# A change to a kernel

A Trainium2 kernel in raw Bass. Each change is traced through the code before it is run; then its result is given, and at the end why.

## The inputs

From the reference program:

~~~python
D_MODEL = 1024
BATCH = 1
SEQ = 512
DEPTH = 2
HEAD_DIM = 64
GROUP_HEADS = 4
GROUP_WIDTH = GROUP_HEADS * HEAD_DIM
N_GROUPS = 4
MIX_WIDTH = N_GROUPS * GROUP_WIDTH
BLOCK = 128
NEG_INF = -1e30
FOX_H = GROUP_HEADS
FOX_BIAS_INIT = 3.0
MLA_H = GROUP_HEADS
MLA_Q_RANK = D_MODEL // 4
MLA_KV_RANK = D_MODEL // 8
MLA_NOPE = HEAD_DIM
MLA_ROPE = HEAD_DIM // 2
MLA_V = HEAD_DIM
ROPE_THETA = 10000.0
SB_H = GROUP_HEADS
SWA_H = GROUP_HEADS
SWA_KV_H = 2
WINDOW = 128
D_FF = ((8 * D_MODEL + 767) // 768) * 256
ALPHA = (2.0 * DEPTH) ** 0.25
BETA = (8.0 * DEPTH) ** -0.25
SPLIT_SIZES = (
    FOX_H * HEAD_DIM, FOX_H * HEAD_DIM, FOX_H * HEAD_DIM, FOX_H,
    MLA_Q_RANK, MLA_KV_RANK, MLA_ROPE,
    SB_H * HEAD_DIM, SB_H * HEAD_DIM, SB_H * HEAD_DIM,
    SWA_H * HEAD_DIM, SWA_KV_H * HEAD_DIM, SWA_KV_H * HEAD_DIM,
)
IN_WIDTH = sum(SPLIT_SIZES)
MIX_WIDTH_2 = D_MODEL
DA_WIDTH = MIX_WIDTH_2 // 2
SC_WIDTH = MIX_WIDTH_2 // 4
DA_HEAD_DIM = 64
Q_BLOCK = 128
def setup_inputs(seed=0):
    out = dict(first_inputs(seed))
    for name, value in second_inputs(seed + 1).items():
        if name != "x":
            out[name + "_2"] = value
    return out
def setup_inputs(seed=0):
    import zlib
    import numpy as np
    out = dict(_drawn_inputs(seed))
    spreads = {}
    factors = {'fox_b_f': 26.392,
     'mla_g_q': 8.0,
     'mla_g_kv': 4.183,
     'swa_sinks': 3.68,
     'mix_g': 2.832,
     'ffn1_norm_2': 4.28,
     'lam_k1_2': 5.857,
     'lam_k2_2': 8.0,
     'subln_gain_2': 20.45,
     'lru_conv_b_2': 13.626,
     'lru_ba_2': 170.939,
     'lru_bx_2': 64.0,
     'ffn2_norm_2': 6.345,
     'final_norm_2': 21.102,
     'mix_norm_2': 3.077,
     'lru_wa_2': 3.109}
    for name, (base, spread) in spreads.items():
        noise = np.random.default_rng([zlib.crc32(name.encode()), seed]).standard_normal(out[name].shape)
        drawn = base * np.exp(spread * noise) if base else spread * noise
        out[name] = __import__('jax').numpy.asarray(drawn.astype(out[name].dtype))
    for name, factor in factors.items():
        out[name] = (out[name] * factor).astype(out[name].dtype)
    return out
~~~

## The kernel

This version passes the check below. Parts that the changes do not touch are left out, as marked.

~~~python
from contextlib import ExitStack, contextmanager
import math
import numpy as np
import concourse.bass as bass
from concourse import mybir
F32 = mybir.dt.float32
F32R = mybir.dt.float32r
ALU = mybir.AluOpType
ACT = mybir.ActivationFunctionType
AX = mybir.AxisListType
P = 128
D = 1024
S = 512
DEPTH = 2
HD = 64
DC = D // P
# ... lines 17 to 22 left out
BUCKETS = 32
SLOTS = 4
UNIT = 8 * P
# ... lines 26 to 32 stand in the diff
N1 = 48
C2 = dict(ffn1=0, mix=8, ffn2=16, sc_w=24, lru_w=30, lru_b=38, ba=40, bx=42, lam=44, subln=46,
          final=47, lq1=55, lk1=56, lq2=57, lk2=58)
N2 = 59
UV_TILES = ((0, 1), (2,), (3,))
LAYERS = ("layer1", "layer2")
# ... lines 39 to 41 left out
LN_HALVED = dict(ln1=DC - 2, ln2=DC - 1)
LN_LAG = 3
LN_SOURCE = dict(ln1=("wo",), ln2=("ffn", "down"))
def ln_parts(tag):
    first = LN_HALVED[tag]
    return [(c, None) for c in range(first)] + [(c, s) for s in range(2) for c in range(first, DC)]
def ln_key(tag, c, s, *name):
    return (*(name or LN_SOURCE[tag]), c) + (() if c < LN_HALVED[tag] else (s,))
# ... lines 50 to 54 left out
GROUP_ITEMS = 2 * TT
# ... lines 56 to 69 left out
def diff_filler_chunks(n):
    for key, begin, end in DIFF_FILLERS:
        if begin <= n < end:
            at = [DC * k // (end - begin) for k in range(end - begin + 1)]
# ... lines 74 to 76 left out
    return next((key for key, _, end in DIFF_FILLERS if end == n), None)
# ... lines 78 to 88 left out
def filler_chunks(n):
    for key, begin, end in FILLERS:
        if begin <= n < end:
            at = [DC * k // (end - begin) for k in range(end - begin + 1)]
# ... lines 93 to 95 left out
    return next((key for key, _, end in FILLERS if end == n), None)
def group_at(n, behind):
    g, at = divmod(n - GROUP_ITEMS - behind, GROUP_ITEMS)
    return GROUPS[g] if at == 0 and 0 <= g < len(GROUPS) - 1 else None
def t5_parts(bank):
    out = []
    for m in range(8):
        lo, hi = max(m * T5W, bank * S), min((m + 1) * T5W, (bank + 1) * S)
# ... lines 104 to 106 left out
class Counts:
# ... lines 108 to 118 left out
    def within(self, layer, l):
        kept, self.lap = self.lap, (layer, l)
        yield
        self.lap = kept
# ... lines 123 to 133 left out
    def __init__(self, counts, sem, name, credit=0):
        self.counts, self.sem, self.name, self.credit = counts, sem, name, credit
# ... lines 136 to 143 left out
        for key in mine:
# ... lines 145 to 147 left out
        self.counts.found[self.name] = self.events
# ... lines 149 to 152 left out
        if self.here(key) in known:
            return self.here(key)
        return key if key in known else next(k for k in ((layer, DEPTH - 1, key) for layer in LAYERS) if k in known)
    def done(self, key, n=1):
        key = self.here(key)
        assert key not in self.events, (self.name, key)
        self.total += n
        self.events[key] = [self.total, {}]
        self.open[-1].append(key)
        self.counts.found[self.name] = self.events
        return self.sem, n
    def number(self, key, rounds=None):
# ... lines 165 to 172 left out
    def after(self, key, rounds=None):
        return self.sem, self.number(key, rounds)
# ... lines 175 to 187 left out
def build(nc, t, known):
    counts = Counts(known)
    loop = counts.loop
    with ExitStack() as ctx:
# ... lines 192 to 196 left out
        counts.signals = []
        def signal(name, credit=0):
            s = Signal(counts, ctx.enter_context(nc.semaphore(name)), name, credit)
            counts.signals.append(s)
            return s
        resid = sb("resid", [P, DC, S])
# ... lines 203 to 205 left out
        ident = sb("ident", [P, P])
# ... lines 207 to 209 left out
        ones = sb("ones", [P, P])
# ... lines 211 to 213 left out
        small = sb("small", [P, 128])
# ... lines 215 to 218 left out
        ln_shift, ln_sum, ln_squares, ln_square = overlay(
# ... lines 220 to 222 left out
        _, t5_lo = overlay(("factor_kept", [P, S], F32), ("t5_lo", [P, 8, 256], F32R))
        sb("place_of_factors", [P, 5 * S])
        work = sb("work", [P, 4, S])
        xn_hi, xn_lo = overlay(("xn_hi", [P, DC, S], F32R), ("xn_lo", [P, DC, S], F32R))
# ... lines 227 to 235 left out
        _, probs, probs_t = overlay(("kept_through_attention", [P, 30, S], F32), ("probs", [P, 8, S], F32),
# ... lines 237 to 243 left out
        _, da_k, mix_hi_late, da_v, _, sc_c, factor_squared, lru_x, lru_g, xr, gate_r, _, _, mix_lo_heads = overlay(
# ... lines 245 to 260 left out
        bank_s = [ctx.enter_context(nc.psum_tensor(f"bank_s{i}", [P, S], F32)) for i in range(4)]
        stat_bank = bank_s[3]
# ... lines 263 to 282 left out
        w_used = signal("w_used", SLOTS)
        sums = signal("sums")
# ... lines 285 to 289 left out
        squared = signal("squared")
        rooted = signal("rooted")
        affine = signal("affine")
        gated = signal("gated")
        act_step = signal("act_step")
        v_read = signal("v_read", 2)
        end_read = signal("end_read")
        x_lo = signal("x_lo")
        value = signal("value")
# ... lines 299 to 304 stand in the diff
        product = signal("product")
        dve_step = signal("dve_step")
        def row_bank(h):
# ... lines 308 to 314 left out
        def _(sp):
            for c in range(0, DC, 2):
                sp.dma_start(resid[:, c, :], t["x"][:, c, :]).then_inc(*x_in[c].done("x", 16))
            with loop(sp, "stream", UNITS // SLOTS) as i:
                for u in range(SLOTS):
                    sp.wait_ge(*w_split.before(("unit", u)))
                    sp.dma_start(raw[:, u, :], t["w_stream"][i, u]
                                 ).then_inc(*raw_in[u].done("unit", 16))
            for c in range(0, DC, 2):
                sp.wait_ge(*scaled.after(("final", c + 1)))
                sp.dma_start(t["out"][:, c:c + 2, :], resid[:, c:c + 2, :]).then_inc(*out_done.done(("out", c), 16))
            sp.wait_ge(*out_done.after(("out", DC - 2)))
        @block.gpsimd
        def _(pool):
            pool.sem_inc(w_split.sem, SLOTS)
            pool.memset(zero[:, :], 0.0).then_inc(*fills.done("zero"))
            pool.memset(ones[:, :], 1.0).then_inc(*fills.done("ones"))
            pool.wait_ge(*fills.after("ones"))
            with loop(pool, "stream", UNITS // SLOTS):
                for u in range(SLOTS):
                    pool.wait_ge(*raw_in[u].after("unit"))
                    pool.wait_ge(w_used.sem, w_split.before(("unit", u))[1])
                    pool.tensor_tensor(zero[:, 1:2], zero[:, 0:1], zero[:, 0:1], ALU.add)
                    pool.tensor_copy(w_hi[:, u, :], raw[:, u, :]).then_inc(*hi_split.done(("unit", u)))
                    pool.wait_ge(*hi_split.after(("unit", u)))
                    pool.tensor_tensor(w_lo[:, u, :], raw[:, u, :], w_hi[:, u, :].bitcast(F32),
                                       ALU.subtract).then_inc(*w_split.done(("unit", u)))
        @block.tensor
        def _(pe):
            def a_bank(key):
# ... lines 345 to 352 left out
            def unit(key):
                pe.wait_ge(w_split.sem, w_used.number(key))
                return w_used.slot(key, SLOTS)
            def mm3(out, lhs_hi, lhs_lo, rhs_hi, rhs_lo, first, last):
                pe.matmul(out, lhs_hi, rhs_hi, start=first, stop=False)
                pe.matmul(out, lhs_hi, rhs_lo, start=False, stop=False)
# ... lines 359 to 370 stand in the diff
                return lambda c: x_lo.after((tag, c))
            def project_rows(tag, n_units, cols):
                per = DC // n_units
                banks = [a_bank((tag, 0)), v_bank((tag, 1)), a_bank((tag, 2)), v_bank((tag, 3))]
                for n in range(n_units):
                    u = unit((tag, "unit", n))
# ... lines 377 to 384 left out
                    mm.then_inc(*w_used.done((tag, "unit", n)))
# ... lines 386 to 390 left out
            def spread(tag, groups=1, diagonal=diag):
                for g in range(groups):
                    pe.wait_ge(*diag_ready.after((tag, g)))
                    pe.matmul(bank_s[g][:, :], ones[:, :], diagonal[:, g * TT:(g + 1) * TT, :], start=True, stop=True
                              ).then_inc(*sums.done((tag, "spread", g)))
            def square_sums(tag, wait=None, source=work[:, 2, :]):
                pe.wait_ge(*(wait or added.after((tag, DC - 1))))
                token_sums((tag, "sum"), source)
            def early_sums(tag, ready, source):
                pe.wait_ge(*ready)
                token_sums((tag, "sum"), source, 0, a_bank(tag))
            def ln_shift_sum(tag):
                pe.wait_ge(*added.after((tag, "first")))
# ... lines 404 to 426 stand in the diff
                banks = [v_bank(("wo", 0)), None, out_in_scores]
                def chunks(c, ks):
                    u = w_used.slot(("wo", c), SLOTS)
                    for k in ks:
                        if c == 0:
                            pe.wait_ge(*x_lo.after(("mixnorm", k)))
                        mm = mm3(banks[c][:, :], *w_tile(u, k), xn_hi[:, k, :], xn_lo[:, k, :], k == 0, k == DC - 1)
# ... lines 434 to 464 left out
            def project_halves(pairs, wait, lag, stats=None, spread_factors=None):
                units, banks = {}, {}
                for s, cut in enumerate(HALVES):
                    for n in range(DC + lag):
                        for p, pair in enumerate(pairs):
# ... lines 470 to 472 left out
                            if p == 0:
                                pe.wait_ge(*wait(c, s))
                            for key, bank in pair:
                                if key not in units:
                                    units[key], banks[key] = unit(key), bank(key)
                                mm = mm3(banks[key][:, cut], *w_tile(units[key], c), xn_hi[:, c, cut], xn_lo[:, c, cut],
                                         c == 0, c == DC - 1)
                                if s == 1 and c == DC - 1:
# ... lines 481 to 487 stand in the diff
                    halves = HALVES if norm and c == DC - 1 else (slice(0, S),)
                    for s, cut in enumerate(halves):
                        key = (tag, "down", c, s) if len(halves) > 1 else (tag, "down", c)
                        b = v_bank(key)
                        for f in range(FC):
# ... lines 493 to 500 left out
                            mm = mm3(b[:, cut], *w_tile(u, i % 8), h_hi[:, f, cut], h_lo[:, f, cut], f == 0, f == FC - 1)
                            if i % 8 == 7 and s == len(halves) - 1:
# ... lines 503 to 511 stand in the diff
            def ffn_rest(tag, done=1):
                with loop(pe, tag, FC // 2 - done):
                    for k in range(2):
# ... lines 515 to 537 stand in the diff
            def late_half(tag, layer, l):
                def stats():
                    with counts.within(layer, l):
                        ln_stats(tag, 1)
                def spread_factors():
                    with counts.within(layer, l):
# ... lines 544 to 592 left out
            def swa_scores(pair, i):
                lo, n, cut = max(i - 1, 0) * P, (i + 1) * P, slice(i * P, (i + 1) * P)
# ... lines 595 to 604 left out
            def sv_chunks(tile, chunks):
                first = w_used.slot(("sv", "unit", 0), SLOTS)
# ... lines 607 to 675 left out
            def diff():
                def scores(item):
                    h, i = item
                    n, cut = (i + 1) * P, slice(i * P, (i + 1) * P)
                    lo = max(i - 1, 0) * P
# ... lines 681 to 730 left out
                ready = {0: a_read.after(("v2", 2)), 1: v_read.after(("k2", 1)), 2: v_read.after(("k2", 2)),
# ... lines 732 to 831 left out
            for l in counts.laps("layer2"):
# ... lines 833 to 847 left out
                for c in range(2):
                    pe.wait_ge(*lru_in.after("lru_w"))
                    pe.wait_ge(*dve_step.after(("xr", c)))
                    for m, name in enumerate("ri"):
                        b = a_bank(("gate", name, c))
                        pe.matmul(b[:, :], lru_w[:, 2 * m + c, :], xr[:, c, :], start=True, stop=True
                                  ).then_inc(*sums.done(("gate", name, c)))
                project(("scc", 1), v_bank)
                for n in range(2):
                    project(("scx", n), v_bank)
# ... lines 858 to 867 stand in the diff
                pe.wait_ge(*dve_step.after("t5_lo"))
                diff()
                ffn("ffn2", is_split("rms3"), ("rms3", None))
            square_sums("final", added.after(("next", DC - 1)))
            spread("final")
        @block.scalar
        def _(act):
            def a_bank(key):
                return bank_a[a_read.slot(key, 2)]
            def split_hi(tag, c, source, dest=xn_hi):
                act.activation(dest[:, c, :], source, ACT.Copy).then_inc(*x_hi.done((tag, c)))
            def split_hi_half(tag, c, s, source):
                act.activation(xn_hi[:, c, HALVES[s]], source, ACT.Copy).then_inc(*x_hi.done((tag, c, s)))
            def square(key, source, out):
                act.activation(out, source, ACT.Square).then_inc(*squared.done(key))
# ... lines 883 to 886 left out
            def copy_bank(key, ready, out, rows=slice(0, P), n=S, func=ACT.Copy, **kw):
                act.wait_ge(*ready.after(key))
                act.activation(out, a_bank(key)[rows, 0:n], func, **kw).then_inc(*a_read.done(key))
            def apply_norm(tag, groups, per, dest):
                for c in range(groups * per):
                    last = c % per == per - 1
                    act.wait_ge(*(scaled if last else value).after((tag, c)))
# ... lines 894 to 898 left out
            def keep_sums(key, g):
                act.wait_ge(*sums.after((key, "sum")))
                act.activation(small[:, g * TT:(g + 1) * TT], a_bank(key)[:, 0:TT], ACT.Copy).then_inc(*a_read.done(key))
            def gained(tag, column, ready):
                for c in range(DC):
                    ready(c)
                    act.activation(xn_hi[:, c, :], resid[:, c, :], ACT.Copy, scale=par2[:, column + c:column + c + 1]
                                   ).then_inc(*x_hi.done((tag, c)))
                    if c >= 2:
                        act.wait_ge(*added.after((tag, max(c - 2, 1))))
                    square((tag, c), resid[:, c, :], work[:, c % 2, :])
            def norm_ln(tag, columns, last=False):
# ... lines 911 to 923 stand in the diff
                        gain, bias = par1[:, g + c:g + c + 1], par1[:, b + c:b + c + 1]
                        hi_gain, hi_bias = (small[:, 64 + c:65 + c], small[:, 72 + c:73 + c]) if last else (gain, bias)
                        act.wait_ge(*scaled.after((tag, c, s)))
                        act.activation(xn_hi[:, c, cut], resid[:, c, cut], ACT.Identity, scale=hi_gain, bias=hi_bias
                                       ).then_inc(*x_hi.done((tag, c, s)))
                        act.activation(resid[:, c, cut], resid[:, c, cut], ACT.Identity, scale=gain, bias=bias
                                       ).then_inc(*affine.done((tag, c, s)))
                        if c in at:
                            at[c]()
                act.activation(small[:, 30:31], ones[:, 0:1], ACT.Sqrt).then_inc(*act_step.done((tag, "root_table")))
# ... lines 934 to 943 left out
                act.wait_ge(*affine.after((tag, DC - 1, 1)))
            def ffn(tag):
# ... lines 946 to 952 left out
                for k in range(2):
                    hidden(k, slice(k, k + 1), "gate0", "up0", "h0")
                with loop(act, tag, FC // 2 - 1) as i:
                    for k in range(2):
                        hidden(k, bass.ds(i * 2 + (2 + k), 1), "gate", "up", "h")
            def ffn_scaled(tag, stats, done=1):
# ... lines 959 to 966 stand in the diff
                    if done == 1 or gate != "gate0":
                        leave_bank(key)
# ... lines 969 to 971 left out
                    act.activation(h_hi[:, at, :], work[:, 2 + k:3 + k, :], ACT.Copy).then_inc(*x_hi.done((tag, h, k)))
# ... lines 973 to 993 left out
            def keep_pair(m):
                tag, p, i = item_at(m)
                lo, n = first_block(tag, i), i + 1 - first_block(tag, i)
# ... lines 997 to 1003 left out
            def stick_item(n):
                tag, p, i = item_at(n)
                w = (i + 1) * P
                for k, h in enumerate(PAIRS["stick"][p]):
# ... lines 1008 to 1012 left out
                    if item_at(n - 2)[0] == "stick":
                        _, q, j = item_at(n - 2)
# ... lines 1015 to 1078 left out
            for l in counts.laps("layer1"):
# ... lines 1080 to 1107 left out
                for h in range(4):
                    for r, part in ((0, 2), (64, 3)):
                        ins = act.activation(aug_q[r:r + 4, h, :], work[0:4, part, :], ACT.Copy, scale=ident[0:4, h:h + 1])
                ins.then_inc(*act_step.done("aug"))
# ... lines 1112 to 1115 left out
                for n, tiles in enumerate(UV_TILES):
                    k = len(tiles)
                    act.wait_ge(*(sums.after(("uv", n)) if n < 2 else w_used.after("ukv")))
                    act.activation(mla_v[:, tiles[0]:tiles[0] + k, :],
                                   a_bank(("uv", n))[:, 0:k * 256].rearrange("p (t c) -> p t c", t=k),
                                   ACT.Copy).then_inc(*a_read.done(("uv", n)))
# ... lines 1122 to 1126 left out
                mix_hi_of(3)
                norm_ln("ln1", ("ln1_g", "ln1_b"))
                ffn("ffn")
# ... lines 1130 to 1135 stand in the diff
                square(("first", c), resid[:, c, :], ln_square[:, c % 2, :])
            for l in counts.laps("layer2"):
                ffn_scaled("ffn1", "rms1", 1 if l else 2)
                gained("rms2", C2["mix"], lambda c: act.wait_ge(*v_read.after(("ffn1", "down", c))))
# ... lines 1140 to 1149 left out
                act.activation(t5_hi[:, :, :], t5, ACT.Copy).then_inc(*act_step.done("t5_hi"))
# ... lines 1151 to 1153 left out
                act.activation(small[:, 98:100], small[:, 96:98], ACT.Exp, scale=-1.0).then_inc(*act_step.done("lam_exp"))
                act.wait_ge(*sums.after("lam_sums"))
                act.activation(small[:, 66:68], stat_bank[:, 8:10], ACT.Exp).then_inc(*act_step.done("lam_sums"))
# ... lines 1157 to 1222 left out
        def _(dve):
# ... lines 1224 to 1232 left out
            def split_lo_half(tag, c, s):
                dve.wait_ge(*x_hi.after((tag, c, s)))
                dve.tensor_tensor(xn_lo[:, c, HALVES[s]], resid[:, c, HALVES[s]], xn_hi[:, c, HALVES[s]].bitcast(F32),
                                  ALU.subtract).then_inc(*x_lo.done((tag, c, s)))
            def diagonals(tag, groups, column, diagonal=diag):
                for g in range(groups):
                    for tile in range(TT):
                        j = g * TT + tile
                        ins = dve.tensor_scalar(diagonal[:, j, :], ident[:, :], small[:, column + j:column + j + 1],
# ... lines 1242 to 1253 left out
            def apply_norm(tag, groups, per, source, par, hi, lo):
                total = groups * per
                for c in range(total + 1):
                    if c < total:
                        g, last = c // per, c % per == per - 1
# ... lines 1259 to 1292 left out
            def norm_ln(tag, ready, last=False):
# ... lines 1294 to 1298 left out
                def evict(c, s):
                    cut = ln_cut(s)
                    dve.wait_ge(*ready(c, s))
                    dve.wait_ge(*dve_step.after((tag, "base", c)))
                    dve.tensor_tensor(resid[:, c, cut], resid[:, c, cut], out_bank(c, s)[:, cut], ALU.add
                                      ).then_inc(*v_read.done(ln_key(tag, c, s)))
                def add_sum(c, s):
                    cut = ln_cut(s)
                    dve.wait_ge(*v_read.after(ln_key(tag, c, s)))
                    if c > 3:
                        dve.wait_ge(*added.after(ln_key(tag, c - 1, s, tag, "sum")))
                    dve.tensor_tensor(ln_sum[:, cut], (resid[:, 2, :] if c == 3 else ln_sum[:, :])[:, cut],
                                      resid[:, c, cut], ALU.add).then_inc(*added.done(ln_key(tag, c, s, tag, "sum")))
                def add_square(c, s):
                    cut = ln_cut(s)
                    dve.wait_ge(*squared.after(ln_key(tag, c, s, tag)))
                    if c > 1:
                        dve.wait_ge(*added.after(ln_key(tag, c - 1, s, tag, "squares")))
                    dve.tensor_tensor(ln_squares[:, cut], (ln_square[:, 0, :] if c == 1 else ln_squares[:, :])[:, cut],
                                      ln_square[:, c % 2, cut], ALU.add
                                      ).then_inc(*added.done(ln_key(tag, c, s, tag, "squares")))
                def factors(s):
                    mean, square, less, var, root, rstd, offset = (small[:, 16 * s + n:16 * s + n + 2]
                                                                   for n in (0, 2, 4, 6, 8, 10, 12))
                    dve.wait_ge(*sums.after((tag, "stats", s)))
                    step(dve.tensor_scalar(mean, bank_s[0][:, 4 * s:4 * s + 2], 1.0 / D, None, ALU.mult), (tag, "mean", s))
                    dve.tensor_scalar(square, bank_s[0][:, 4 * s + 2:4 * s + 4], 1.0 / D, 1e-5, ALU.mult, ALU.add
                                      ).then_inc(*dve_step.done((tag, "square", s)))
                    step(dve.scalar_tensor_tensor(out=less, in0=mean, scalar=-1.0, in1=mean, op0=ALU.mult, op1=ALU.mult),
                         (tag, "less", s))
                    dve.tensor_tensor(var, square, less, ALU.add).then_inc(*dve_step.done((tag, "var", s)))
                    dve.wait_ge(*rooted.after((tag, s)))
# ... lines 1331 to 1342 stand in the diff
                                             scalar=col(par2, C2, "ffn1", c), in1=xn_hi[:, c, HALVES[s]].bitcast(F32),
                                             op0=ALU.mult, op1=ALU.subtract).then_inc(*x_lo.done((tag, c, s)))
# ... lines 1345 to 1351 stand in the diff
                        if 1 <= n <= DC:
                            if n == 1:
                                dve.wait_ge(*sums.after((tag, "offset", s)))
# ... lines 1355 to 1363 stand in the diff
                    dve.tensor_tensor(small[:, 64:72], par1[:, C1["ln2_g"]:C1["ln2_g"] + DC],
                                      par2[:, C2["ffn1"]:C2["ffn1"] + DC], ALU.mult)
                    dve.tensor_tensor(small[:, 72:80], par1[:, C1["ln2_b"]:C1["ln2_b"] + DC],
                                      par2[:, C2["ffn1"]:C2["ffn1"] + DC], ALU.mult).then_inc(*dve_step.done((tag, "gained")))
                for c in range(2):
                    dve.wait_ge(*ready(c, None))
                    dve.scalar_tensor_tensor(out=resid[:, c, :], in0=resid[:, c, :], scalar=ALPHA, in1=out_bank(c, None)[:, :],
                                             op0=ALU.mult, op1=ALU.add).then_inc(*v_read.done(ln_key(tag, c, None)))
                dve.wait_ge(*v_read.after(ln_key(tag, 1, None)))
                dve.tensor_tensor(work[:, 3, :], resid[:, 0, :], resid[:, 1, :], ALU.add).then_inc(*added.done((tag, "first")))
# ... lines 1374 to 1377 left out
                for c in range(2):
                    dve.tensor_tensor(resid[:, c, :], resid[:, c, :], ln_shift[:, :], ALU.add).then_inc(*centered.done((tag, c)))
                late = LN_HALVED[tag] < DC - 1
                early = ln_parts(tag).index((DC - 1, 0)) + 1
                for c, s in ln_parts(tag)[2:early]:
# ... lines 1383 to 1386 left out
                    if 3 <= c < DC - 1:
                        add_sum(c, s)
                    if s is None or c == DC - 2:
                        add_square(c - 1, None)
                    if c == DC - 1:
                        add_square(DC - 2, 0 if late else None)
# ... lines 1393 to 1404 stand in the diff
                    dve.wait_ge(*a_read.after((tag, gate, k)))
                    dve.wait_ge(*w_used.after((tag, up, k)))
                    dve.tensor_tensor(work[:, 2 + k, :], work[:, k, :], v_bank((tag, up, k))[:, :], ALU.mult
                                      ).then_inc(*v_read.done((tag, up, k)))
                    hidden_lo(tag, k, at, h)
                for k in range(2):
                    hidden(k, slice(k, k + 1), "gate0", "up0", "h0")
                with loop(dve, tag, FC // 2 - 1) as i:
                    for k in range(2):
                        hidden(k, bass.ds(i * 2 + (2 + k), 1), "gate", "up", "h")
            def hidden_lo(tag, k, at, h):
                dve.wait_ge(*x_hi.after((tag, h, k)))
# ... lines 1417 to 1424 stand in the diff
                    if done == 1 or gate != "gate0":
                        times_factor(work[:, 2 + k, :], v_read.done((tag, up, k)), w_used.after((tag, up, k)),
# ... lines 1427 to 1444 left out
            def down(tag, after_chunk):
                for c in range(DC):
                    key = (tag, "down", c)
                    dve.wait_ge(*down_ready(tag, c))
                    dve.scalar_tensor_tensor(out=resid[:, c, :], in0=v_bank(key)[:, :], scalar=0.5,
                                             in1=resid[:, c, :], op0=ALU.mult, op1=ALU.add).then_inc(*v_read.done(key))
                    after_chunk(c)
            def keep(key, ready, out, rows=slice(0, P), n=S):
                dve.wait_ge(*ready.after(key))
                dve.tensor_copy(out, v_bank(key)[rows, 0:n]).then_inc(*v_read.done(key))
# ... lines 1455 to 1457 left out
            def largest(n):
                tag, p, i = item_at(n)
                width = min(i + 1, 2) * P + 1 if tag == "swa" else (i + 1) * P
                for k, h in enumerate(PAIRS[tag][p]):
                    key = (tag, h, i)
                    at = 32 + 2 * (n % GROUP_ITEMS) + k
# ... lines 1464 to 1466 left out
            def normalize(n):
                tag, p, i = item_at(n)
                width = min(i + 1, 2) * P + 1 if tag == "swa" else (i + 1) * P
                at = 2 * (n % GROUP_ITEMS)
# ... lines 1471 to 1477 left out
            def break_stick(n):
                tag, p, i = item_at(n)
                w = (i + 1) * P
                for k, h in enumerate(PAIRS["stick"][p]):
                    key, at = ("stick", h, i), 2 * n + k
# ... lines 1483 to 1537 left out
            def mix_diagonals(g, groups):
# ... lines 1539 to 1541 left out
                for x in range(g, g + groups):
                    for j in range(x * TT, (x + 1) * TT):
                        ins = dve.tensor_scalar(diag[:, j, :], ident[:, :], small[:, j:j + 1], None, ALU.mult)
                    ins.then_inc(*diag_ready.done(("mixrow", x)))
            def mix_apply_chunk(c):
# ... lines 1547 to 1552 left out
                ins = dve.scalar_tensor_tensor(out=work[:, c % 4, :], in0=qmix[:, c, :], scalar=col(par1, C1, "mix_g", c),
# ... lines 1554 to 1591 left out
            for l in counts.laps("layer1"):
# ... lines 1593 to 1635 left out
                for r, part in ((0, 2), (64, 3)):
                    ins = dve.tensor_scalar(aug_k[r + 32:r + 36, :], work[0:4, part, :], -1.0, None, ALU.mult)
# ... lines 1638 to 1651 left out
                for h in range(4):
                    r = slice(h * ROPE, (h + 1) * ROPE)
                    ins = dve.tensor_tensor(work[64:96, h, :], b[r, :], rope[r, 1, :], ALU.mult)
                ins.then_inc(*v_read.done(("uq", 4)))
# ... lines 1656 to 1666 left out
                if l == DEPTH - 1:
                    dve.wait_ge(*par2_in.after("first"))
                norm_ln("ln2", lambda c, s: sums.after(("ffn", "down", c, s)) if s == 0 else down_ready("ffn", c),
                        l == DEPTH - 1)
            for c in range(1, DC):
                dve.wait_ge(*squared.after(("first", c)))
                if c > 1:
# ... lines 1674 to 1679 stand in the diff
                for m, (q, k) in enumerate((("lq1", "lk1"), ("lq2", "lk2"))):
                    ins = dve.tensor_tensor(small[0:HD, 64 + m:65 + m], par2[0:HD, C2[q]:C2[q] + 1],
                                            par2[0:HD, C2[k]:C2[k] + 1], ALU.mult)
                ins.then_inc(*dve_step.done("lam_products"))
# ... lines 1684 to 1696 left out
                for c in range(2):
# ... lines 1698 to 1702 left out
                    for d in (1, 2, 3):
                        ins = dve.scalar_tensor_tensor(out=xr[:, c, d:S], in0=lru_x[:, c, 0:S - d], scalar=w(3 - d),
# ... lines 1705 to 1728 left out
                def keep_q(n):
                    dve.wait_ge(*w_used.after(("q2", n)))
                    dve.scalar_tensor_tensor(out=mix2[:, n, :], in0=v_bank(("q2", n))[:, :], scalar=HD ** -0.5,
                                             in1=scale_by[:, :], op0=ALU.mult, op1=ALU.mult).then_inc(*v_read.done(("q2", n)))
                def keep_k(n):
                    times_factor(da_k[:, n, :], v_read.done(("k2", n)), w_used.after(("k2", n)), v_bank(("k2", n))[:, :])
                for c in range(2):
                    dve.wait_ge(*act_step.after(("tanh", c)))
                    step(dve.tensor_scalar(lru_x[:, c, :], gate_r[:, c, :], 1.0, None, ALU.add), ("t1", c))
                    step(dve.reciprocal(lru_x[:, c, :], lru_x[:, c, :]), ("t2", c))
                    step(dve.scalar_tensor_tensor(out=gate_r[:, c, :], in0=gate_r[:, c, :], scalar=2.0,
                                                  in1=lru_x[:, c, :], op0=ALU.mult, op1=ALU.mult), ("mult2", c))
# ... lines 1741 to 1746 stand in the diff
                         ("h", c))
# ... lines 1748 to 1754 stand in the diff
                    step(dve.tensor_scalar(mix2[:, 4 + c, :], sc_x[:, c, :], w(2), None, ALU.mult), ("conv", c, 0))
                    for d in (1, 2):
                        step(dve.scalar_tensor_tensor(out=mix2[:, 4 + c, d:S], in0=sc_x[:, c, 0:S - d], scalar=w(2 - d),
# ... lines 1758 to 1773 left out
                def head_variance(first, n):
                    cols = slice(first * TT, (first + n) * TT)
                    dve.wait_ge(*a_read.after(("subln", first + n - 1)))
                    dve.tensor_scalar(small[:, cols], small[:, cols], 1.0 / P, 1e-5, ALU.mult, ALU.add
                                      ).then_inc(*dve_step.done(("headvar", first)))
                def head_diagonals(first, n):
# ... lines 1780 to 1782 left out
                    for h in range(first, first + n):
                        for j in range(h * TT, (h + 1) * TT):
                            ins = dve.tensor_scalar(diag[:, j, :], ident[:, :], small[:, j:j + 1], None, ALU.mult)
# ... lines 1786 to 1865 left out
def _row_units(w):
    per = UNIT // w.shape[1]
    return [w[n * per * P:(n + 1) * per * P].reshape(per, P, -1).transpose(1, 0, 2).reshape(P, UNIT)
            for n in range(DC // per)]
# ... lines 1870 to 1877 left out
def _units(a):
    half_of = (np.arange(ROPE) + ROPE // 2) % ROPE
    pairs = [0, 2, 1, 3]
    out = []
    for l in range(DEPTH):
        w = a["w_in"][l]
        cut = dict(zip("fq fk fv fg cq ckv kr sq sk sv wq wk wv".split(), np.split(
            w, np.cumsum([256, 256, 256, 4, 256, 128, 32, 256, 256, 256, 256, 128]), axis=1)))
        first = np.zeros((D, P), np.float32)
# ... lines 1887 to 1905 left out
        wo[768:] = wo[768:].reshape(4, HD, D)[pairs].reshape(256, D)
        out += _proj_units(wo) + _ffn_units(a["w_gate"][l], a["w_up"][l], a["w_down"][l])
    for l in range(DEPTH):
        q, k, v, b, c, x, lx, lg = np.split(a["w_in_2"][l], [512, 1024, 1536, 1792, 2048, 2304, 2560], axis=1)
        out += _ffn_units(a["ffn1_gate_2"][l], a["ffn1_up_2"][l], a["ffn1_down_2"][l])
# ... lines 1911 to 1917 stand in the diff
    assert len(out) == UNITS
    return np.stack(out).reshape(UNITS // SLOTS, SLOTS, P, UNIT)
def _parameters(a):
    pairs = [0, 2, 1, 3]
    par1 = np.zeros((DEPTH, P, N1), np.float32)
    par2 = np.zeros((DEPTH + 1, P, N2 + 2), np.float32)
# ... lines 1924 to 1937 left out
        for name, source in (("ffn1", "ffn1_norm_2"), ("mix", "mix_norm_2"), ("ffn2", "ffn2_norm_2"),
                             ("lru_b", "lru_conv_b_2"), ("lam", "lru_lambda_2"), ("subln", "subln_gain_2")):
# ... lines 1940 to 1956 left out
def _tables():
    at = np.arange(P)
# ... lines 1959 to 1965 left out
    scale = f32(96.0 ** -0.5)
# ... lines 1967 to 1977 left out
    return dict(ident=np.eye(P, dtype=f32), mask=causal, strict=strict,
                bucket_of=bucket_of, rope=np.ascontiguousarray(rope), alibi=np.ascontiguousarray(alibi))
# ... lines 1980 to 1985 left out
def program(nc, ins):
    t = {name: nc.dram_tensor(f"in_{name}", a.shape, F32, kind="ExternalInput").ap() for name, a in ins.items()}
    t["out"] = nc.dram_tensor("out_0", (P, DC, S), F32, kind="ExternalOutput").ap()
    rows = nc.dram_tensor("t5_rows", (8, P, T5W), F32, kind="Internal")
# ... lines 1990 to 1992 left out
def kernel(**inputs):
    from concourse import bacc
    from concourse.bass_utils import run_bass_kernel_spmd
    ins = arrays(inputs)
# ... lines 1997 to 2005 left out
~~~

## The check

Each version is built for the chip and then run in the instruction-level simulator with its race detector on. The run must end, and the outputs must be finite and agree with the reference within bounds. A version can fail by a data race, a semaphore race, a deadlock, NaN or inf, wrong values, a read of memory that it has not written, or a refusal by the build. The simulator fills memory that was never written with NaN and refuses most reads of bytes that still belong to an earlier tile.

## Change 1, to the kernel above

~~~diff
--- before.py
+++ after.py
@@ -26,7 +26,7 @@
 FFN_UNITS = 3 * FC
 B1_PROJ = 22
 B1_UNITS = B1_PROJ + DC + FFN_UNITS
-B2_PROJ = 24
+B2_PROJ = 22
 B2_UNITS = 2 * FFN_UNITS + B2_PROJ + DC
 UNITS = DEPTH * (B1_UNITS + B2_UNITS)
 C1 = dict(mix_g=0, ln1_g=8, ln1_b=16, ln2_g=24, ln2_b=32, g_q=40, g_kv=42, b_f=43, sink=44)
@@ -299,6 +299,7 @@
         centered = signal("centered")
         scaled = signal("scaled")
         diag_ready = signal("diag_ready")
+        offset_ready = signal("offset_ready")
         row_max = signal("row_max")
         probs_ready = signal("probs_ready")
         added = signal("added")
@@ -359,12 +360,14 @@
                 return pe.matmul(out, lhs_lo, rhs_hi, start=False, stop=last)
             def w_tile(u, k, n=P):
                 return w_hi[:, u, k * n:(k + 1) * n], w_lo[:, u, k * n:(k + 1) * n]
-            def project(key, bank, wait=None, hi=xn_hi, lo=xn_lo):
+            def project(key, bank, wait=None, hi=xn_hi, lo=xn_lo, inside={}):
                 u = unit(key)
                 b = bank(key)
                 for c in range(DC):
                     if wait:
                         pe.wait_ge(*wait(c))
+                    if c in inside:
+                        inside[c]()
                     mm = mm3(b[:, :], *w_tile(u, c), hi[:, c, :], lo[:, c, :], c == 0, c == DC - 1)
                 mm.then_inc(*w_used.done(key))
             def is_split(tag):
@@ -404,23 +407,26 @@
                 pe.matmul(bank_s[0][:, :], ones[:, :], work[:, 3, :], start=True, stop=True
                           ).then_inc(*sums.done((tag, "shift")))
             def ln_stats(tag, s):
-                pairs = (((ln_sum[:, :], added.after(ln_key(tag, DC - 2, s, tag, "sum"))),
-                          (resid[:, DC - 1, :], v_read.after(ln_key(tag, DC - 1, s)))),
-                         ((ln_squares[:, :], added.after(ln_key(tag, DC - 2, s, tag, "squares"))),
-                          (ln_square[:, (DC - 1) % 2, :], squared.after(ln_key(tag, DC - 1, s, tag)))))
-                for n, pair in enumerate(pairs):
-                    for _, ready in pair:
+                late = tuple(c for c in (DC - 2, DC - 1) if s and c >= LN_HALVED[tag]) or (DC - 1,)
+                last = late[0] - 1
+                of_sums = [(ln_sum, added.after(ln_key(tag, last, s, tag, "sum")))]
+                of_squares = [(ln_squares, added.after(ln_key(tag, last, s, tag, "squares")))]
+                for c in late:
+                    of_sums.append((resid[:, c, :], v_read.after(ln_key(tag, c, s))))
+                    of_squares.append((ln_square[:, c % 2, :], squared.after(ln_key(tag, c, s, tag))))
+                for n, sources in enumerate((of_sums, of_squares)):
+                    for _, ready in sources:
                         pe.wait_ge(*ready)
                     for t in range(2):
                         column = bank_s[0][:, 4 * s + 2 * n + t:4 * s + 2 * n + t + 1]
                         tile = slice((2 * s + t) * P, (2 * s + t + 1) * P)
-                        for k, (source, _) in enumerate(pair):
-                            mm = pe.matmul(column, source[:, tile], ones[:, 0:1], start=k == 0, stop=k == 1,
+                        for k, (source, _) in enumerate(sources):
+                            mm = pe.matmul(column, source[:, tile], ones[:, 0:1], start=k == 0, stop=k == len(sources) - 1,
                                            skip_group_check=True)
                 mm.then_inc(*sums.done((tag, "stats", s)))
             def ln_spread(tag, s):
                 for n, name in enumerate(("rstd", "offset")):
-                    pe.wait_ge(*diag_ready.after((tag, name, s)))
+                    pe.wait_ge(*(offset_ready.after((tag, s)) if n else diag_ready.after((tag, name, s))))
                     pe.matmul(factor_banks(s)[n][:, HALVES[1]], ones[:, :], work[:, 2 + s, HALVES[n]], start=True, stop=True,
                               skip_group_check=True).then_inc(*sums.done((tag, name, s)))
             def project_out(tag):
@@ -481,7 +487,7 @@
                                     mm.then_inc(*w_used.done(key))
                         if stats and s == 0 and n == 1:
                             stats()
-                        if spread_factors and s == 0 and n == DC:
+                        if spread_factors and s == 0 and n == 6:
                             spread_factors()
             def down(tag, norm=None, done=1):
                 for c in range(DC):
@@ -503,9 +509,9 @@
                                 mm.then_inc(*w_used.done((tag, "wd", i // 8)))
                             elif f == FC - 1:
                                 mm.then_inc(*sums.done(key))
-                            if s == 1 and f == 5:
+                            if s == 1 and f == 3:
                                 ln_stats(norm, 0)
-                            if s == 1 and f == 17:
+                            if s == 1 and f == 14:
                                 ln_spread(norm, 0)
                     if norm and c == 2:
                         ln_shift_sum(norm)
@@ -515,23 +521,19 @@
                         project((tag, "gate", k), a_bank)
                         project((tag, "up", k), v_bank)
             def ffn(tag, split, stats):
-                for k in range(2):
-                    project((tag, "gate0", k), a_bank, None if k else split)
-                    if k == 0:
-                        square_sums(*stats)
-                    project((tag, "up0", k), v_bank)
-                    if k == 0:
-                        spread(stats[0])
+                project((tag, "gate0", 0), a_bank, split)
+                project((tag, "up0", 0), v_bank, inside={3: lambda: square_sums(*stats)})
+                project((tag, "gate0", 1), a_bank, inside={2: lambda: spread(stats[0])})
+                project((tag, "up0", 1), v_bank)
                 ffn_rest(tag)
                 down(tag)
             def ffn_halves(tag):
                 project_halves([[((tag, "gate0", k), a_bank), ((tag, "up0", k), v_bank)] for k in range(2)],
                                lambda c, s: x_lo.after(("ln2", c, s)), LN_LAG, *late_half("ln2", "layer1", DEPTH - 1))
                 project((tag, "gate1", 0), a_bank)
-                square_sums("rms1", added.after(("first", DC - 1)), ln_sum[:, :])
-                project((tag, "up1", 0), v_bank)
-                spread("rms1")
-                project((tag, "gate1", 1), a_bank)
+                project((tag, "up1", 0), v_bank,
+                        inside={4: lambda: square_sums("rms1", added.after(("first", DC - 1)), ln_sum[:, :])})
+                project((tag, "gate1", 1), a_bank, inside={2: lambda: spread("rms1")})
                 project((tag, "up1", 1), v_bank)
                 ffn_rest(tag, 2)
                 down(tag, None, 2)
@@ -858,10 +860,6 @@
                 project(("q2", 0), v_bank)
                 project(("k2", 0), v_bank)
                 project_rows("v2", 4, S)
-                for n in range(2):
-                    unit(("pad", n))
-                    pe.matmul(stat_bank[:, 2:4], ones[:, :], ones[:, 0:2], start=True, stop=True
-                              ).then_inc(*w_used.done(("pad", n)))
                 project(("q2", 1), v_bank)
                 pe.wait_ge(*v_read.after(("k2", 0)))
                 pe.wait_ge(*v_read.after(("v2", 3)))
@@ -911,13 +909,20 @@
                 g, b = (C1[x] for x in columns)
                 def square_of(c, s):
                     act.wait_ge(*(centered.after((tag, c)) if c < 2 else v_read.after(ln_key(tag, c, s))))
-                    if c > 1:
+                    if c > 1 and (c, s) != (DC - 1, 1):
                         act.wait_ge(*added.after(ln_key(tag, max(c - 2, 1), s, tag, "squares")))
+                    if (c, s) == (DC - 1, 1):
+                        act.wait_ge(*sums.after((tag, "stats", 0)))
                     square(ln_key(tag, c, s, tag), resid[:, c, ln_cut(s)], ln_square[:, c % 2, ln_cut(s)])
                 def factors(s):
                     act.wait_ge(*dve_step.after((tag, "var", s)))
                     act.activation(small[:, 16 * s + 8:16 * s + 10], small[:, 16 * s + 6:16 * s + 8], ACT.Sqrt
                                    ).then_inc(*rooted.done((tag, s)))
+                    act.wait_ge(*dve_step.after((tag, "offset", s)))
+                    for t in range(2):
+                        ins = act.activation(work[:, 2 + s, (2 + t) * P:(3 + t) * P], ident[:, :], ACT.Copy,
+                                             scale=small[:, 16 * s + 12 + t:16 * s + 13 + t])
+                    ins.then_inc(*offset_ready.done((tag, s)))
                 def apply(s, at):
                     cut = HALVES[s]
                     for c in range(DC):
@@ -959,8 +964,6 @@
                 def leave_bank(key):
                     act.wait_ge(*w_used.after(key))
                     act.activation(work[:, key[2], :], a_bank(key)[:, :], ACT.Copy).then_inc(*a_read.done(key))
-                for k in range(2 * (done - 1)):
-                    leave_bank((tag, "gate0", k))
                 root(stats, 1)
                 def hidden(k, at, gate, up, h):
                     key = (tag, gate, k)
@@ -1130,6 +1133,9 @@
                 norm_ln("ln2", ("ln2_g", "ln2_b"), l == DEPTH - 1)
             act.wait_ge(*sums.after(("ln2", "stats", 1)))
             for c in range(DC):
+                if c == 6:
+                    for k in range(2):
+                        copy_bank(("ffn1", "gate0", k), w_used, work[:, k, :])
                 act.wait_ge(*affine.after(("ln2", c, 1)))
                 if c >= 2:
                     act.wait_ge(*added.after(("first", max(c - 2, 1))))
@@ -1331,12 +1337,9 @@
                     step(dve.reciprocal(rstd, root), (tag, "rstd", s))
                     dve.scalar_tensor_tensor(out=offset, in0=mean, scalar=-1.0, in1=rstd, op0=ALU.mult, op1=ALU.mult
                                              ).then_inc(*dve_step.done((tag, "offset", s)))
-                    for n, (name, factor_of) in enumerate((("rstd", rstd), ("offset", offset))):
-                        dve.wait_ge(*dve_step.after((tag, name, s)))
-                        for t in range(2):
-                            at = slice((2 * n + t) * P, (2 * n + t + 1) * P)
-                            ins = dve.tensor_scalar(work[:, 2 + s, at], ident[:, :], factor_of[:, t:t + 1], None, ALU.mult)
-                        ins.then_inc(*diag_ready.done((tag, name, s)))
+                    for t in range(2):
+                        ins = dve.tensor_scalar(work[:, 2 + s, t * P:(t + 1) * P], ident[:, :], rstd[:, t:t + 1], None, ALU.mult)
+                    ins.then_inc(*diag_ready.done((tag, "rstd", s)))
                 def split_lo_gained(c, s):
                     dve.wait_ge(*x_hi.after((tag, c, s)))
                     dve.scalar_tensor_tensor(out=xn_lo[:, c, HALVES[s]], in0=resid[:, c, HALVES[s]],
@@ -1345,7 +1348,7 @@
                 def apply(s, at):
                     cut, (rstd, offset) = HALVES[s], factor_banks(s)
                     dve.wait_ge(*sums.after((tag, "rstd", s)))
-                    for n in range(DC + 3):
+                    for n in range(DC + 2):
                         if n < DC:
                             dve.tensor_tensor(resid[:, n, cut], resid[:, n, cut], rstd[:, HALVES[1]], ALU.mult
                                               ).then_inc(*dve_step.done((tag, "times", n, s)))
@@ -1355,9 +1358,9 @@
                             dve.wait_ge(*dve_step.after((tag, "times", n - 1, s)))
                             dve.tensor_tensor(resid[:, n - 1, cut], resid[:, n - 1, cut], offset[:, HALVES[1]], ALU.add
                                               ).then_inc(*scaled.done((tag, n - 1, s)))
-                        if n >= 3:
-                            dve.wait_ge(*affine.after((tag, n - 3, s)))
-                            (split_lo_gained if last else lambda c, s: split_lo_half(tag, c, s))(n - 3, s)
+                        if n >= 2:
+                            dve.wait_ge(*affine.after((tag, n - 2, s)))
+                            (split_lo_gained if last else lambda c, s: split_lo_half(tag, c, s))(n - 2, s)
                         if n in at:
                             at[n]()
                 if last:
@@ -1393,12 +1396,7 @@
                 factors(0)
                 if late:
                     evict(DC - 2, 1)
-                    add_sum(DC - 2, 1)
-                def last_part():
-                    evict(DC - 1, 1)
-                    if late:
-                        add_square(DC - 2, 1)
-                apply(0, {1: last_part, 5: lambda: factors(1)})
+                apply(0, {1: lambda: evict(DC - 1, 1), 5: lambda: factors(1)})
                 apply(1, {})
             def ffn(tag):
                 def hidden(k, at, gate, up, h):
@@ -1417,8 +1415,6 @@
                 dve.tensor_tensor(h_lo[:, at, :], work[:, 2 + k:3 + k, :], h_hi[:, at, :].bitcast(F32),
                                   ALU.subtract).then_inc(*x_lo.done((tag, h, k)))
             def ffn_scaled(tag, stats, done=1):
-                for k in range(2 * (done - 1)):
-                    keep((tag, "up0", k), w_used, work[:, 2 + k, :])
                 factor(stats)
                 def hidden(k, at, gate, up, h):
                     times_factor(work[:, k, :], value.done((tag, gate, k)), a_read.after((tag, gate, k)))
@@ -1674,6 +1670,9 @@
                     dve.wait_ge(*added.after(("first", c - 1)))
                 dve.tensor_tensor(ln_sum[:, :], ln_square[:, 0, :] if c == 1 else ln_sum[:, :], ln_square[:, c % 2, :],
                                   ALU.add).then_inc(*added.done(("first", c)))
+                if c == 4:
+                    for k in range(2):
+                        keep(("ffn1", "up0", k), w_used, work[:, 2 + k, :])
             for l in counts.laps("layer2"):
                 ffn_scaled("ffn1", "rms1", 1 if l else 2)
                 down("ffn1", lambda c: gained_lo("rms2", C2["mix"], c))
@@ -1741,6 +1740,8 @@
                     keep_scx(c)
                 for c in range(2):
                     step(dve.tensor_tensor(xr[:, c, :], xr[:, c, :], gate_i[:, c, :], ALU.mult), ("ix", c))
+                    if c == 1:
+                        keep_k(0)
                     dve.wait_ge(*act_step.after(("mult", c)))
                     step(dve.tensor_tensor(xr[:, c, :], xr[:, c, :], gate_r[:, c, :], ALU.mult), ("b", c))
                     step(dve.tensor_tensor_scan(lru_x[:, c, :], lru_a[:, c, :], xr[:, c, :], 0.0, ALU.mult, ALU.add),
@@ -1748,7 +1749,8 @@
                     dve.wait_ge(*act_step.after(("gelu", c)))
                     dve.tensor_tensor(mix2[:, 6 + c, :], lru_x[:, c, :], lru_g[:, c, :], ALU.mult
                                       ).then_inc(*dve_step.done(("mix2", 6 + c)))
-                    (keep_k if c else keep_q)(0)
+                    if c == 0:
+                        keep_q(0)
                 def short_conv(c):
                     w = lambda k: par2[:, C2["sc_w"] + 2 * k + c:C2["sc_w"] + 2 * k + c + 1]
                     dve.wait_ge(*v_read.after(("scx", c)))
@@ -1911,7 +1913,7 @@
         for w in (lg, lx, c, x):
             out += _proj_units(w)
         q, k = _proj_units(q), _proj_units(k)
-        out += [q[0], k[0]] + _row_units(v) + [np.zeros((P, UNIT), np.float32)] * 2
+        out += [q[0], k[0]] + _row_units(v)
         out += [q[1], k[1], q[2], k[2], q[3], k[3]] + _proj_units(b)
         out += _proj_units(a["w_out_2"][l])
         out += _ffn_units(a["ffn2_gate_2"][l], a["ffn2_up_2"][l], a["ffn2_down_2"][l])
~~~

### Trace

1. The hunks in order.
- `B2_PROJ` 24 to 22: the unit count and stream length.
- New semaphore `offset_ready`.
- `project` gains `inside`, called per chunk before that chunk's matmuls.
- `ln_stats`: sums chunk DC-2 directly for s=1 where it is halved; column accumulation in `bank_s[0]`.
- `ln_spread`: the offset waits on `offset_ready`.
- `project_halves`: `spread_factors` at n == 6 instead of DC.
- `down`: `ln_stats` at f == 3, `ln_spread` at f == 14.
- `ffn`, `ffn_halves`: statistics moved inside projections.
- Pad units removed on PE and in `_units`.
- ACT `norm_ln`: the square of (7,1) waits `("stats", 0)`; offset diagonals go to ACT.
- ACT and DVE: bank copies of `gate0`/`up0` moved ahead of `ffn_scaled`.
- DVE `norm_ln`: offset diagonal gone, lag 3 to 2, `last_part` reduced.
- DVE layer2: `keep_k(0)` moved earlier.

2. Units. Two pads per lap leave both PE and `_units`, DEPTH=2, so UNITS falls by 4. SLOTS=4 keeps UNITS // SLOTS whole if it was whole. The pads presumably aligned slots: `w_used.slot(key, SLOTS)` must give one slot for a key that is used in both laps if the laps are real loops. `counts.laps` bodies are Python-generated with `l`, since `if l == DEPTH - 1` is a Python test and `1 if l else 2` too, and `within(layer, l)` sets `lap`; keys carry (layer, l, key). The slot is therefore taken per lap. Inner `loop(pe, tag, FC // 2 - done)` is a hardware loop: FC = D_FF/128; D_FF = ((8192+767)//768)*256 = 11*256 = 2816, FC = 22. The ffn body uses k=0,1 with gate and up, 4 units per trip, which returns to the same slot whatever the start. FFN_UNITS = 66. B1_UNITS = 22+8+66 = 96, a multiple of 4. B2_UNITS = 132+24+8 = 164 before, a multiple of 4, and 162 now. Total 2*(96+162) = 516, and 516/4 = 129, whole. Layer2 lap 1 starts at slot 2. Is any slot hard-coded? `sv_chunks` and `chunks` use `w_used.slot`; the pool indexes u in stream order. Pool's `hi_split.done(("unit", u))` counts cycle through slots. Closed by the 4-unit loop body and the per-key slot.

3. Does removal of the pads break consecutive pairing? The w_out and b units shift by two and are looked up by key. `down` takes its units `i // 8` in its own loop. 66 units per ffn, start arbitrary. The two pad matmuls wrote `stat_bank[:, 2:4]`; no printed reader uses columns 2:4 (lam sums read 8:10). Closed.

4. `ln_stats` for s=1. For ln2, `LN_HALVED["ln2"]` = 7, late = (7,), last = 6: same as before. For ln1 it is 6, so late = (6, 7), last = 5. The key `ln_key("ln1", 5, 1, tag, "sum")` drops s since 5 < 6: `added` ("ln1","sum",5), full width. `add_sum(5, None)` is done there. `add_square(5, None)` runs when c == DC-2 = 6 ("if s is None or c == DC - 2"): with s=0, c=6, `add_square(5, None)`. Good, it writes the full `ln_squares`. Then `add_square(6, 0)` updates only the first half, and `add_sum(6,0)` only the first half. Thus columns 256..511 stop at chunk 5 and the matmuls add 6 and 7: the total is right.

5. Buffers: `ln_square[:, 0, half 1]` holds chunk 6 s=1, and slot 1 chunk 7 s=1. For s=1, does anything overwrite them? The square for (7,1) writes slot 1's second half, which held chunk 5's full square; `add_square(5)` must have read it. The wait is now `sums.after((tag,"stats",0))`. PE's stats 0 waited on `added` ("squares", 6, 0) for ln1, which follows ("squares",5) through DVE's own wait; transitively ordered. For ln2, stats 0 last = late[0]-1 = 6 with s=0: "squares", 6 follows ("squares",5). Sound. For (6,1) in ln1 the wait is `added` of max(4,1), s=1, key 4 full: slot 0 held chunk 4. Good.

6. For ln2, `add_square(6, None)` with `late` False at c == 7 s=0: done before stats. Does stats 1 need "squares" 6 in full? Yes, present. `last_part` formerly called `evict(7,1)`; it still does. For ln1 `evict(DC-2,1)` stays and `add_sum(6,1)` goes. No reader of ("ln1","sum",6,1) remains in printed lines.

7. When does ACT issue the (7,1) square? In lines left out; after stats 0, PE needs the (7,0) square and (6,0). ACT order: parts (6,0),(7,0),(6,1),(7,1), presumably with `factors(0)` and `apply(0)` interleaved. The (7,1) wait on stats 0 comes after the (7,0) square, so no cycle; PE stats 0 in `down` falls at f==3 of the (7,1) part, with no dependence on (7,1). Closed.

8. Offset diagonals on ACT: DVE `offset` is made after `rooted`; ACT `factors` first signals `rooted`, then waits on `dve_step` offset. DVE between waits for ACT only on `rooted`. No cycle. ACT writes `work[:, 2+s, 256:512]` while DVE writes 0:256 of the same row: disjoint. Scale columns `16*s+12+t` match `offset` at 12. The earlier reader of `work[:, 3, :]` is the shift matmul ("shift" sum), which reads the full row; s=1 writes row 3. ACT for s=1 is after `dve_step` var 1, after stats 1, after shift on PE. For s=0 row 2: its previous readers are earlier in the layer; DVE formerly wrote it after stats 0. ACT now writes after DVE's `offset`, so after anything DVE had seen before that, stats 0 included. Closed.

9. WAR in the other direction: `work[:, 2/3]` is later written, among others, by the ffn's `work[:, 2 + k]` and the moved `keep`. `keep(("ffn1","up0",k), w_used)` writes `work[:, 2+k]` at c == 4 of the "first" additions. The ln2 spread for s=1 reads `work[:, 3, :]`; its completion `sums (ln2, offset, 1)` was awaited by DVE in `apply(1)` at n==1. So DVE is ordered after it, and for s=0 likewise. And the w_used wait for up0 means PE has passed the spreads. Who else reads `work[:, 2]`? `square_sums("rms1", ..., ln_sum)` uses another source. Good.

10. ACT copies gate0 into `work[:, 0..1, :]` at c == 6. Are the "first" squares in `ln_square`, not `work`? `ln_square[:, c % 2]`; `ln_square` does not overlay `work`, since its group lies on `place_of_factors`, whose `sb` stands before `work`. Previous readers of `work[:, 0:2]`: DVE's ffn hidden multiplication `work[:, k]`, far earlier. Does the bank copy signal use the same `a_read` key? ("ffn1","gate0",k) under `within`? The copies stand outside any lap: `here(key)` maps with `lap`. Before, `leave_bank` ran in layer2 lap 0, so the key carried ("layer2", 0, ...). The lookup falls back: `return key if key in known else next(k for k in ((layer, DEPTH - 1, key) ...`. PE records `w_used.done((tag,"gate0",k))` in `ffn_halves`, and readers elsewhere use the key.

11. The banks: PE takes `a_bank(("ffn1","gate0",k))` = `bank_a[a_read.slot(key, 2)]` with the wait for the previous release. If PE's `ffn_halves` runs within layer2 lap 0, the key it looks up is ("layer2",0,key); `a_read.done` outside a lap records the bare key. `number`'s resolution: if here(key) is unknown, the bare key is used when known. ("layer2",1,("ffn1","gate0",k)) is also known from lap 1, but lap 0 does not collide, since here gives lap 0. ACT outside: `w_used.after(("ffn1","gate0",k))`: here is the bare key; if PE recorded it in lap ("layer2",0), the bare key is unknown and the fallback takes ("layer1",1,...) or else ("layer2", 1, key), the lap-1 value.12. Whether PE's `ffn_halves` records inside lap 0 stands in lines left out, as does the body of `here`. `late_half("ln2", "layer1", DEPTH - 1)` re-enters the lap explicitly, and the fallback exists for lookups outside a lap, but neither settles it. A bare record on PE resolves both ways, so nothing printed shows a failure.

13. Lag 2 in `apply`: at n=5 DVE needs `affine(3, 0)` before `factors(1)`. ACT runs `at[c]` after `affine(c)`; if its `factors(1)` stood at c=2 there would be a cycle, at c=3 or 4 none. That table is left out. x_lo(3,0) is issued at n=5; PE posts stats 1 after n==1, needing x_lo(1,0), issued at DVE n=3. PE's spread after n==6 needs x_lo(6,0), DVE n=8, which is after `factors(1)`. No printed cycle.

14. `ffn_halves`: gate1 0 needs `a_read` of gate0 0, released at ACT c==6 ahead of the last "first" squares; up0 is kept at DVE c==4. The rms1 sums inside up1 wait for ("first",7), which needs only those. In `ffn`, sums and spread use `stat_bank` and `bank_s`, apart from the open projection banks. `keep_q(0)` then `keep_k(0)` retain their `v_read` order.

15. Forecast: every printed access closes. The riskiest is the 7,1 square over chunk 5's slot, closed by `sums.after((tag, "stats", 0))`; remaining doubt is a deadlock through the lap lookup or ACT's hidden `at` table.

Verdict before the run: it passes the check (chance of passing: 70 in 100).

### Result

The version deadlocked.

~~~text
DeadlockException: Deadlock detected!
simulate(): machine quiescent with 47 timeline(s) still parked — deadlock:
  core 0 I-127: parked on SemWait { wait: SyncWait { sync_type: semaphore, id: 122, ant_name: Some("w_used"), wait_mode: sem_ge_reg, wait_value: None, wait_reg: Some("Pool_tmp_124") }, receive_overhead_ns: 35 }
  core 0 I-12857: parked on SemWait { wait: SyncWait { sync_type: semaphore, id: 122, ant_name: Some("w_used"), wait_mode: sem_ge_imm, wait_value: Some(359), wait_reg: None }, receive_overhead_ns: 8 }
  core 0 I-15612: parked on SemWait { wait: SyncWait { sync_type: semaphore, id: 122, ant_name: Some("w_used"), wait_mode: sem_ge_imm, wait_value: Some(360), wait_reg: None }, receive_overhead_ns: 7 }
  core 0 I-17211: parked on SemWait { wait: SyncWait { sync_type: semaphore, id: 121, ant_name: Some("w_split"), wait_mode: sem_ge_reg, wait_value: None, wait_reg: Some("SP_tmp_63") }, receive_overhead_ns: 0 }
[cut]
~~~

## Trying a fix

Step 12 describes this fallback: 2*96 + 162 + `SLOTS` gives 358, so `w_used` 359 and 360 are lap-1 `gate0` 0 and `up0` 0. The waits belong to the moved `copy_bank` and `keep`, which need lap 0's keys. The message is cut before PE.

~~~diff
--- before.py
+++ after.py
@@ -1135,6 +1135,7 @@
             for c in range(DC):
                 if c == 6:
-                    for k in range(2):
-                        copy_bank(("ffn1", "gate0", k), w_used, work[:, k, :])
+                    with counts.within("layer2", 0):
+                        for k in range(2):
+                            copy_bank(("ffn1", "gate0", k), w_used, work[:, k, :])
                 act.wait_ge(*affine.after(("ln2", c, 1)))
                 if c >= 2:
@@ -1672,6 +1673,7 @@
                                   ALU.add).then_inc(*added.done(("first", c)))
                 if c == 4:
-                    for k in range(2):
-                        keep(("ffn1", "up0", k), w_used, work[:, 2 + k, :])
+                    with counts.within("layer2", 0):
+                        for k in range(2):
+                            keep(("ffn1", "up0", k), w_used, work[:, 2 + k, :])
             for l in counts.laps("layer2"):
                 ffn_scaled("ffn1", "rms1", 1 if l else 2)
~~~

Within lap 0 the waits, the banks and the recorded `a_read` and `v_read` keys all name the tiles that `ffn_halves` fills, and their order among the events stays. The waits at 359 and 360 come after both laps of layer1, so the new `norm_ln` order has already run. Layer2 has not: some of its unit slots now shift by two without the pads, and a race there could have been hidden. The pass remains more likely. Chance of passing: 79 in 100.

The patched version passed the check.

The run confirms that both hunks together cure the fault: ACT and DVE now look up layer2's lap 0, and no second fault shows up in the simulator; the patched version was not run on a chip. The body of `here` and the call of `ffn_halves` on PE are left out, so that PE records these keys under layer2's lap 0 is read from the wait values and borne out by the pass. Neither hunk was tested alone. No order is added, and nothing of the change is given up. One reference is off: "Step 12 describes this fallback", but the lap-1 value stands at the end of step 11.

## Why change 1 failed

A bare key takes its meaning from the lap in force where it is looked up; outside every lap, a key that has no bare record goes to `next(k for k in ((layer, DEPTH - 1, key) ...`, which picks a last lap. The rule is the code's. Before the change `ffn_scaled` made both calls inside lap 0, which protected them. The emitted waits cannot be met, so a chip would hang too; the Trainium skill's page on hangs lists unsatisfiable waits as a cause.

The trace in hindsight. Step 12 went wrong. Step 11 had written that the fallback takes "the lap-1 value", and step 12 closed with "A bare record on PE resolves both ways, so nothing printed shows a failure", choosing the harmless branch unchecked. The printed `late_half` pointed the other way: it re-enters layer1 with `counts.within(layer, l)` around `ln_stats`, which suits a caller working in another lap. Step 2 already held 96 and 162, enough to see how far ahead a lap-1 target lies.

Step 14 rested on the same assumption: "released at ACT c==6" holds only if the wait names lap 0. Step 15 named the lap lookup as remaining doubt, yet forecast a pass. Its other doubt, ACT's left-out `at` table, brought no deadlock in the patched version.

To carry over. When a wait or a signal moves out of the loop that scopes its key, resolve the key again at the new place, through each fallback, and compute the semaphore value it yields against what the waiting engines must first release.
